# A change to a kernel

A Trainium2 kernel in raw Bass. Each change is traced through the code before it is run; then its result is given, and at the end why.

## The inputs

From the reference program:

~~~python
D_MODEL = 1024
BATCH = 1
SEQ = 512
DEPTH = 1
DEC_BATCH = 8
DEC_SEQ = 8
PAST_LEN = 2048
PAGE_SIZE = 128
ROPE_THETA = 500000.0
EPS = 1e-6
H_A = 8
HKV_A = 2
DH_A = 64
ROT_A = DH_A // 4
H_IDX = 4
D_IDX = 64
ROT_IDX = D_IDX // 4
TOPK_MAX = 256
H_B = 8
DN_B = 64
DR_B = 32
DV_B = 64
D_CQ = 384
D_C = 256
PEER_HEADS = 8
N_KEYS = 128
N_EXPERTS = N_KEYS * N_KEYS
D_KEY = 128
PEER_TOPK = 16
Q_BLOCK = 128
PEER_BLOCK = 128
IN_WIDTHS = (H_A * DH_A, HKV_A * DH_A, HKV_A * DH_A, H_IDX * D_IDX, D_IDX, H_IDX, D_CQ, D_C, DR_B)
IN_OFFSETS = tuple(sum(IN_WIDTHS[:i + 1]) for i in range(len(IN_WIDTHS) - 1))
D_IN = sum(IN_WIDTHS)
D_MIX = H_A * DH_A + H_B * DV_B
kernel_name = "hymba_dsa_mla_peer_step"
_drawn_inputs = setup_inputs
def setup_inputs(seed: int = 0) -> dict:
    key = jax.random.key(seed)
    ks = jax.random.split(key, 32)
    f32 = jnp.float32
    n_pages = PAST_LEN // PAGE_SIZE
    n_used = DEC_BATCH * n_pages
    n_phys = n_used + max(1, n_used // 4)
    def nrm(k, shape, scale=1.0):
        return jax.random.normal(k, shape, f32) * scale
    def gain(k, d):
        return 1.0 + 0.05 * jax.random.normal(k, (d,), f32)
    page_table = jax.random.permutation(ks[7], n_phys)[:n_used].reshape(DEC_BATCH, n_pages).astype(jnp.int32)
    return {
        'x_prompt': nrm(ks[0], (BATCH, SEQ, D_MODEL)),
        'x_sample': nrm(ks[1], (DEC_BATCH, DEC_SEQ, D_MODEL)),
        'cache_a_k': nrm(ks[2], (n_phys, PAGE_SIZE, HKV_A, DH_A)),
        'cache_a_v': nrm(ks[3], (n_phys, PAGE_SIZE, HKV_A, DH_A)),
        'cache_a_kidx': nrm(ks[4], (n_phys, PAGE_SIZE, D_IDX)),
        'cache_b_ckv': nrm(ks[5], (n_phys, PAGE_SIZE, D_C)),
        'cache_b_kpe': nrm(ks[6], (n_phys, PAGE_SIZE, DR_B)),
        'page_table': page_table,
        'g_norm_mix': gain(ks[8], D_MODEL),
        'w_in': nrm(ks[9], (D_MODEL, D_IN), D_MODEL ** -0.5),
        'g_q_a': gain(ks[10], DH_A),
        'g_k_a': gain(ks[11], DH_A),
        'g_k_idx': gain(ks[12], D_IDX),
        'g_cq': gain(ks[13], D_CQ),
        'w_uq': nrm(ks[14], (D_CQ, H_B * (DN_B + DR_B)), D_CQ ** -0.5),
        'g_ckv': gain(ks[15], D_C),
        'w_uk': nrm(ks[16], (D_C, H_B * DN_B), D_C ** -0.5),
        'w_uv': nrm(ks[17], (D_C, H_B * DV_B), D_C ** -0.5),
        'g_q_b': gain(ks[18], DN_B + DR_B),
        'g_k_b': gain(ks[19], DN_B + DR_B),
        'w_out': nrm(ks[20], (D_MIX, D_MODEL), D_MIX ** -0.5),
        'g_norm_ffn': gain(ks[21], D_MODEL),
        'w_peer_q': nrm(ks[22], (D_MODEL, PEER_HEADS * D_KEY), D_MODEL ** -0.5),
        'peer_sub_keys': nrm(ks[23], (PEER_HEADS, 2, N_KEYS, D_KEY // 2), (D_KEY // 2) ** -0.5),
        'peer_u': nrm(ks[24], (N_EXPERTS, D_MODEL), D_MODEL ** -0.5),
        'peer_v': nrm(ks[25], (N_EXPERTS, D_MODEL), PEER_HEADS ** -0.5),
    }
def setup_inputs(seed=0):
    import zlib
    import numpy as np
    out = dict(_drawn_inputs(seed))
    spreads = {}
    factors = {'g_q_a': 3.614, 'g_cq': 3.957, 'g_q_b': 4.176, 'g_k_b': 3.906}
    for name, (base, spread) in spreads.items():
        noise = np.random.default_rng([zlib.crc32(name.encode()), seed]).standard_normal(out[name].shape)
        drawn = base * np.exp(spread * noise) if base else spread * noise
        out[name] = __import__('jax').numpy.asarray(drawn.astype(out[name].dtype))
    for name, factor in factors.items():
        out[name] = (out[name] * factor).astype(out[name].dtype)
    return out
~~~

## The kernel

This version passes the check below. Parts that the changes do not touch are left out, as marked.

~~~python
from contextlib import ExitStack
import concourse.bass as bass
from concourse import mybir
F32 = mybir.dt.float32
I32 = mybir.dt.int32
U32 = mybir.dt.uint32
ALU = mybir.AluOpType
ACT = mybir.ActivationFunctionType
AX = mybir.AxisListType.X
ds = bass.ds
P = 128
D = 1024
SEQ = 512
NB, NT = 8, 8
NTOK = NB * NT
PAST = 2048
PAGE = 128
NPG = PAST // PAGE
NPHYS = 160
HA, KVA, DH = 8, 2, 64
HI, DI = 4, 64
HB, DN, DR, DV = 8, 64, 32, 64
DQK = DN + DR
DCQ, DC = 384, 256
PH, NK, DK, TK = 8, 128, 128, 16
# ... lines 26 to 29 left out
NTILE = SEQ // P + 1
# ... lines 31 to 35 left out
G = HA // KVA
KTOP_P = min(256, SEQ // 4)
KTOP_S = min(256, (PAST + NT) // 4)
# ... lines 39 to 41 left out
def program(nc, a, o):
    ctx = ExitStack()
    with ctx:
# ... lines 45 to 102 left out
        work.at = qk_at
# ... lines 104 to 111 left out
        after = Region(KEPT_END, SIZE)
        w_out = after.view(KD, D)
        g_ffn = after.view(D)
        skT = after.view(PH, NK)
        iota16 = after.view(TK)
# ... lines 117 to 121 left out
        w_all = after.view(NB, HI * NT)
        PERS_END = after.at
        HBUF_AT = SIZE - 2 * D
        hbuf = Region(HBUF_AT, SIZE).view(2, D)
        att = Region(PERS_END, HBUF_AT)
        s_cur = att.view(2, SEQ)
# ... lines 128 to 134 stand in the diff
        w_diag = att.view(HI, NTOK)
        early = Region(OT_AT, att.at)
        ukT = early.view(4, DC)
        sk = early.view(PH * 2, DK // 2)
# ... lines 139 to 142 left out
        I_ROW_AT = late.at
        sel_s = late.view(NPG + 1, NTOK)
        oT_s = late.view(KD, P)
        i_row = Region(I_ROW_AT, late.at).view(PAST + NT)
        olT = late.view(2, HB, NTOK)
        experts = late.view(NTILE, P, dt=U32)
        gates = late.view(NTILE, P)
        acts = late.view(2, P)
        wts = late.view(2, P)
        accT = late.view(KD, P)
# ... lines 153 to 158 left out
        c_s = pages_of_c.view(NPG + 1, DC + 1)
        w_out_0 = Region(OT_AT, HBUF_AT).view(KD, SEQ)
        X_END = 14480
# ... lines 162 to 167 left out
        pe_s = mixer.view(NPG + 1, DR)
# ... lines 169 to 171 left out
        X = Region(0, X_END)
# ... lines 173 to 175 left out
        sv = X.view(PH, 2, TK)
        si = X.view(PH, 2, TK, dt=U32)
        sif = X.view(PH, 2, TK)
        SPK_AT = X.at
        s_pk = X.view(2 * PH, NK)
        cand = Region(SPK_AT, X_END).view(PH, TK * TK)
        hot = Region(SPK_AT, X_END).view(PH * TK, TK)
        cv = X.view(PH, TK)
        ci = X.view(PH, TK, dt=U32)
        ci2 = X.view(PH, TK, dt=U32)
        cif = X.view(2, PH, TK)
        esel = X.view(2, PH, TK)
        m_gate = X.view(PH)
        X = Region(0, X_END)
# ... lines 190 to 193 left out
        X = Region(0, X_END)
# ... lines 195 to 230 left out
        S = {n: sem(n) for n in (
# ... lines 232 to 238 left out
            "kidx_in0", "kidx_in1", "kidxT_made", "i_turned", "i_ready", "i_scored", "i_evac", "i_summed", "i_rows", "i_kept", "i_chosen", "i_back", "sel_made", "sel_kept",
# ... lines 240 to 244 left out
        def hold(eng, s, value):
            if value > 0:
                eng.wait_ge(s, value)
        def meet(eng, k):
            eng.drain()
            eng.sem_inc(all_here, 1)
            eng.wait_ge(all_here, 5 * k)
        NCONST = 16 * (12 + HA + KVA)
# ... lines 253 to 260 stand in the diff
        def tile_of(k):
            t = min(k // P, NTILE - 1)
            return t, k - t * P
        def fetch_u(k):
            return k + max(0, k - LAG)
        def fetch_v(m):
            return min(m + LAG + 1, NCOLS) + m
# ... lines 268 to 285 stand in the diff
            for name, first, last, marks in chain:
                assert first >= end, (name, first, end)
                end = last
                for j in range(marks):
                    plan[first + j * (last - first) // marks].append(name)
        def advance(k, parts):
            for name in plan[k]:
                if name in parts:
                    next(parts[name])
        def all_of(steps):
            for _ in steps:
                pass
        def over(parts):
            for name, part in parts.items():
                assert next(part, None) is None and sum(x.count(name) for x in plan) > 0, name
        def unit(n):
            blk, kind, i = UNITS[n]
            nk = (blk + 1) * P
            rows = slice(blk * P, nk)
# ... lines 305 to 310 left out
        def _(sp):
            sp.dma_start(ident[:], a["c_ident"]).then_inc(ident_in, 16)
            sp.dma_start(xall[:, 0:4, :], a["x_prompt"].rearrange("a (t p) d -> p (a t) d", p=P)).then_inc(x_in, 16)
            for half in range(2):
                sp.dma_start(xall[NTOK * half:NTOK * (half + 1), 4, :], a["x_sample"].rearrange("a t d -> (a t) d")).then_inc(x_in, 16)
# ... lines 316 to 327 left out
            sp.dma_start(g_ckv[:], row("g_ckv", DC)).then_inc(const_in, 16)
# ... lines 329 to 332 left out
            def store(t, dst):
                n = P if dst == "p" else NTOK
                for name, c0, w in (("a_k", OKA, 128), ("a_v", OVA, 128), ("a_kidx", OKI, DI), ("b_ckv", OCKV, DC), ("b_kpe", OKPE, DR)):
                    out = o[f"{dst}_{name}"]
                    rows = out[ds(t * P, P), :] if dst == "p" else out
                    sp.dma_start(rows, cur[0:n, c0:c0 + w]).then_inc(rows_out, 16)
            sp.sem_inc(rows_left, 1)
            with sp.Fori(0, NTILE - 1) as t:
# ... lines 341 to 343 left out
                sp.sem_inc(rows_left, 1)
# ... lines 345 to 347 left out
            sp.sem_inc(rows_left, 1)
            meet(sp, 1)
            def load_w_out(dst, c0, w):
                for k in range(KVA):
                    rows = a["w_out"][k * G * DH:(k + 1) * G * DH, c0:c0 + w].rearrange("(g d) n -> d g n", g=G)
                    sp.dma_start(dst[k * DH:(k + 1) * DH, 0:G, :], rows).then_inc(S["w_out_in"], 16)
# ... lines 354 to 359 left out
            sp.dma_start(iota16[:], a["c_iota16"]).then_inc(S["g_ffn_in"], 16)
# ... lines 361 to 382 left out
            def mixer_b(b):
                for q in range(NPG + 4):
                    yield
                    if q == NPG + 2 and b + 1 < NB:
# ... lines 387 to 390 left out
                for j in range(15):
                    if j in (10, 11, 12) and b + 1 < NB:
                        hold(sp, S["b_weighted"], 3 * b + j - 9)
# ... lines 394 to 401 stand in the diff
                yield
                for b in range(NB):
                    for j in range(MI):
                        if j == 4 and b + 2 < NB:
                            hold(sp, S["i_turned"], 4 * (b + 1))
                            load_kidx(b + 2)
                        yield
            def index_rows():
                for j in range(6):
                    if j == 5:
                        hold(sp, S["i_rows"], 5)
                        load_w_pq()
                    yield
            def a_init():
                hold(sp, S["a_made"], 1)
                load_k(0)
                yield
                load_v(0)
                yield
# ... lines 421 to 430 left out
            def latent():
                hold(sp, S["bo_kept"], NB)
                load_w_out(w_out_0, 0, SEQ)
                load_w_out(w_out_1, SEQ, SEQ)
                yield
                hold(sp, S["ao_kept"], NB)
                load_w_pq()
                yield
# ... lines 439 to 445 left out
            sp.wait_ge(S["b_made"], 1)
# ... lines 447 to 449 left out
            parts = {f"b{b}": mixer_b(b) for b in range(NB)}
# ... lines 451 to 453 left out
            for k in range(STEPS):
                advance(k, parts)
            over(parts)
            all_of(y_store(NTILE - 1))
            sp.wait_ge(S["y_out"], 16 * NTILE)
        @block.gpsimd
        def _(pool):
            meet(pool, 1)
            def fetch(f, table, t, n):
                r = f % NRING
                hold(pool, freed[r], f // NRING)
                pool.indirect_dma_start(ring[:, r, :], None, a[table], bass.IndirectOffsetOnAxis(ap=experts[:, t, n:n + 1], axis=0)).then_inc(landed[r], 16)
            pool.wait_ge(S["o_up"], 2 * 4)
            for k in range(NCOLS + LAG):
# ... lines 468 to 474 stand in the diff
        @block.scalar
        def _(act):
            sc = nc.scalar.activation
# ... lines 478 to 503 left out
            def project(t, following):
# ... lines 505 to 526 left out
                nc.scalar.activation(vb[:, ds(t, 1), :], ps[7][:].unsqueeze(1), ACT.Copy).then_inc(up_ready, 1)
# ... lines 528 to 547 left out
            for i in range(1, 4):
                act.wait_ge(S["idx_summed"], i)
                nk = (i + 1) * P
                for h in range(HI):
                    act.wait_ge(S["idx_scored"], HI * (i - 1) + h + 1)
                    sc(relus[:, h, 0:nk], ps[4 + h][:, 0:nk], ACT.Relu).then_inc(S["idx_relu"], 1)
            def prepare():
# ... lines 555 to 563 left out
                sc(q_pe[0:DR], qbT[DN:DQK, :, SAMP:SAMP + NTOK], ACT.Copy).then_inc(S["compact"], 1)
# ... lines 565 to 587 left out
            def norm(t, junk):
                hold(act, S["mixed"], 2 * t + 2)
                sc(junk, xall[:, t, :], ACT.Square, accum_out=stat[:, 40:41]).then_inc(S["f_sum"], 1)
# ... lines 591 to 593 left out
                sc(stat[:, 42:43], stat[:, 41:42], ACT.Sqrt).then_inc(S["f_root"], 1)
# ... lines 595 to 598 left out
            for n in range(NU):
# ... lines 600 to 604 left out
                def keep_p(m):
# ... lines 606 to 608 left out
                    sc(pT[:, m % 2, 0:w], ps[2 + m % 2][:, 0:w], ACT.Copy).then_inc(S["pT_ready"], 1)
# ... lines 610 to 619 left out
            def route(t, packed=False, started=False):
                if not started:
                    yield from norm(t, h2T[:].rearrange("p c k -> p (c k)"))
                yield
                act.wait_ge(S["h_turned"], t + 1)
                for j, bank in enumerate((3, 5)):
                    last = sc(h2T[:, 4 * j:4 * j + 4, :], ps[bank][:].rearrange("p (c k) -> p c k", c=4), ACT.Copy)
                last.then_inc(S["h2T"], 1)
                yield
                def keep_q(j, bank):
                    act.wait_ge(S["q_up"], 2 * t + j + 1)
# ... lines 631 to 637 stand in the diff
                    sc(s_pk[rows, x:x + 4, :], ps[bank][rows, :].rearrange("p (h k) -> p h k", h=4), ACT.Copy).then_inc(S["s_kept"], 1)
                for j in range(4):
                    yield
# ... lines 641 to 647 left out
                keep_s(1, 5)
                yield
                keep_s(2, 3)
# ... lines 651 to 666 stand in the diff
                    if 2 <= q <= NPG + 2:
                        n = n0 + q - 2
                        act.wait_ge(S["nope"], n + 1)
                        hold(act, S["reduced"], n - 1)
                        sc(sq_s[:, n % 2, :], ps[2][:], ACT.Square).then_inc(S["squared"], 1)
                    yield
                    if q <= NPG:
# ... lines 674 to 676 left out
                        sc(cT_s[:, n % 2, 0:2, :], ps[n % 2][:, 0:2 * P].rearrange("p (c k) -> p c k", c=2), ACT.Copy)
                        sc(cT_s[0:DR, n % 2, 2, :], ps[n % 2][0:DR, 2 * P:3 * P], ACT.Copy).then_inc(S["c_ready"], 1)
# ... lines 679 to 681 left out
                sc(norm_s[:], norm_s[:], ACT.Sqrt).then_inc(S["b_root"], 1)
# ... lines 683 to 685 left out
                sc(s_s[:], s_s[:], ACT.Exp, scale=DQK ** -0.5).then_inc(S["b_exped"], 1)
# ... lines 687 to 692 left out
            def index():
                yield
                yield
                act.wait_ge(S["kidxT_made"], 1)
                for b in range(NB):
                    for j in range(4):
                        yield
                        act.wait_ge(S["i_turned"], 4 * b + j + 1)
                        hold(act, S["i_scored"], b)
                        if j == 0:
                            sc(kidxT[0:DI, NPG, 0:NT], kiT_s[0:DI, b * NT:(b + 1) * NT], ACT.Copy)
                        sc(kidxT[0:DI, 4 * j:4 * j + 4, :], ps[3 + 2 * (j % 2)][0:DI, :].rearrange("p (g k) -> p g k", g=4), ACT.Copy).then_inc(S["i_ready"], 1)
                    for j in range(4):
                        yield
            def index_rows():
                for q in range(5):
                    yield
                    act.wait_ge(S["i_rows"], q + 1)
                    w = 4 * P if q < 4 else NT
                    sc(i_row[0:NTOK, 4 * P * q:4 * P * q + w], ps[3 + 2 * (q % 2)][0:NTOK, 0:w], ACT.Copy).then_inc(S["i_kept"], 1)
                yield
            def chosen_keys():
                yield
                yield
                act.wait_ge(S["i_back"], 2)
                sc(sel_s[:, 0:8, :], ps[3][:].rearrange("p (g t) -> p g t", g=8), ACT.Copy)
                sc(sel_s[:, 8:16, :], ps[5][:].rearrange("p (g t) -> p g t", g=8), ACT.Copy).then_inc(S["sel_kept"], 1)
                yield
                act.wait_ge(S["i_back"], 3)
                act.wait_ge(S["sel_made"], 1)
                sc(sel_s[0:NT, NPG, :], ps[3][0:NT, 0:NTOK], ACT.Copy).then_inc(S["sel_kept"], 1)
                yield
            def mixer_a(b):
# ... lines 726 to 732 left out
                for q, (g0, n) in enumerate(group_cols(NPG + 1, 4)):
# ... lines 734 to 737 left out
                    sc(kT_s[:, q % 2, 0:n, :], ps[3][:, 0:n * P].rearrange("p (g k) -> p g k", g=n), ACT.Copy).then_inc(S["k_ready"], 1)
# ... lines 739 to 742 left out
                sc(sa_s[:], sa_s[:], ACT.Exp, scale=DH ** -0.5).then_inc(S["a_exped"], 1)
# ... lines 744 to 746 left out
                for c in range(KVA):
                    r = slice(64 * c, 64 * c + 64)
                    last = sc(oT_s[r, 0:G, b * NT:(b + 1) * NT], ps[5][r, 32 * c:32 * c + 32].rearrange("p (g t) -> p g t", g=G), ACT.Copy)
                last.then_inc(S["ao_kept"], 1)
                yield
            def latent():
                yield
                act.wait_ge(S["v_lat"], 1)
                for j in range(4):
                    for c in range(2):
                        r = slice(64 * c, 64 * c + 64)
                        sc(oT_s[r, G + j, 0:NTOK], ps[3][r, P * j + 64 * c:P * j + 64 * c + 64], ACT.Copy)
                act.drain()
                sc(oT_s[:, :, NTOK:2 * NTOK], oT_s[:, :, 0:NTOK], ACT.Copy).then_inc(S["lat_kept"], 1)
                yield
# ... lines 762 to 769 stand in the diff
                hold(act, S["y_turned"], t)
                for j in range(2):
                    last = sc(accT[:, 4 * j:4 * j + 4, :], ps[6 + j][:].rearrange("p (c k) -> p c k", c=4), ACT.Copy)
                last.then_inc(S["accT"], 1)
            for k in range(STEPS):
                m = k - LAG
                if k % GRP == 1 and 1 < k <= NCOLS + 1:
                    j = k // GRP - 1
                    act.wait_ge(S["dotted"], j + 1)
                    t, n = tile_of(GRP * j)
                    sc(acts[:, t % 2, n:n + GRP], acts[:, t % 2, n:n + GRP], ACT.Gelu_apprx_tanh).then_inc(S["gelu"], 1)
                if 0 <= m < NCOLS:
                    t, n = tile_of(m)
                    if m % GRP == 0:
                        act.wait_ge(S["wts"], m // GRP + 1)
# ... lines 785 to 787 left out
                    sc(ring[:, r, :], ring[:, r, :], ACT.Copy, scale=wts[:, t % 2, n:n + 1]).then_inc(S["scaled_row"], 1)
# ... lines 789 to 793 left out
        def _(dve):
            v = nc.vector
            def settle():
                dve.drain()
# ... lines 798 to 812 left out
            def x_norm(t):
                hold(dve, x_sum, t + 1)
                v.tensor_scalar(stat[:, 1:2], stat[:, 0:1], 1.0 / D, EPS, ALU.mult, ALU.add).then_inc(x_mean, 1)
# ... lines 816 to 820 left out
            def project(t, following):
                hold(dve, tile_kept, t + 1)
                hold(dve, cur_ready, t + 1)
                at = 0
# ... lines 825 to 836 left out
                v.tensor_scalar(stat[:, 28:29], stat[:, 28:29], 1.0 / DC, EPS, ALU.mult, ALU.add).then_inc(cur_mean, 1)
# ... lines 838 to 840 left out
                heads = cur[:, 0:640].rearrange("p (h d) -> p h d", d=DH)
# ... lines 842 to 853 left out
                v.tensor_copy(kb[:, :, DN:DQK], cur[:, OKPE:OKPE + DR].unsqueeze(1).broadcast_to([P, HB, DR])).then_inc(cur_normed, 1)
# ... lines 855 to 866 left out
                v.tensor_scalar(stat[:, 32:48], stat[:, 32:48], 1.0 / DQK, EPS, ALU.mult, ALU.add).then_inc(up_mean, 1)
# ... lines 868 to 873 left out
                v.tensor_tensor(qb[:], qb[:], g_qk[:, 0:1, :].broadcast_to([P, HB, DQK]), ALU.mult).then_inc(up_normed, 1)
# ... lines 875 to 887 left out
            dve.sem_inc(S["idx_summed"], 1)
            rows = [sel[:, i - 1, 0:(i + 1) * P] for i in range(1, 4)]
            seen = [causal[:, 384 - i * P:384 - i * P + (i + 1) * P] for i in range(4)]
            for i in range(1, 4):
# ... lines 892 to 895 left out
                dve.sem_inc(S["idx_summed"], 1)
            def mix_add(t, banks):
                for j, bank in enumerate(banks):
                    dve.wait_ge(S["o_up"], 2 * t + j + 1)
                    x1 = xall[:, t, 512 * j:512 * j + 512]
                    v.tensor_tensor(x1, x1, ps[bank][:], ALU.add).then_inc(S["mixed"], 1)
            def norm(t):
                yield
                dve.wait_ge(S["f_sum"], t + 1)
                v.tensor_scalar(stat[:, 41:42], stat[:, 40:41], 1.0 / D, EPS, ALU.mult, ALU.add).then_inc(S["f_mean"], 1)
# ... lines 906 to 924 left out
            for n in range(NU):
# ... lines 926 to 940 left out
                if blk < 3:
                    v.match_replace(row_, stat[:, 8:16], row_, TAKEN)
                    if n % 16 == 15:
                        settle()
                        v.tensor_scalar(row_, row_, TAKEN, -NEG, ALU.is_equal, ALU.mult)
                        settle()
                        v.scalar_tensor_tensor(row_, row_, NEG, seen[blk + 1], ALU.add, ALU.add)
                if n == 26:
                    mix_add(0, (6, 7))
# ... lines 950 to 955 left out
            settle()
            out(NU - 1)
            def route(t):
# ... lines 959 to 965 stand in the diff
                    for x in range(n):
                        v.max(values(x)[:, 0:8], scores(x))
                        if x == half - 1:
# ... lines 969 to 971 left out
                    for x in range(n):
                        v.max_index(indices(x)[:, 0:8], values(x)[:, 0:8], scores(x))
                        if x == half - 1:
# ... lines 975 to 977 left out
                    for x in range(n):
                        v.match_replace(scores(x), values(x)[:, 0:8], scores(x), TAKEN)
                        if x == half - 1:
# ... lines 981 to 983 left out
                    for x in range(n):
                        v.max(values(x)[:, 8:16], scores(x))
                        if x == half - 1:
# ... lines 987 to 989 left out
                    for x in range(n):
                        v.max_index(indices(x)[:, 8:16], values(x)[:, 8:16], scores(x))
                        if x == half - 1:
# ... lines 993 to 1061 stand in the diff
                    if q == 0:
                        dve.wait_ge(S["pe_in"], 16 * (NPG + 1) * (b + 1))
                        v.tensor_tensor(pe_sq[:], pe_s[:], pe_s[:], ALU.mult).then_inc(S["pe_sq"], 1)
                        settle()
                        v.tensor_reduce(pe_norm[:], pe_sq[:], AX, ALU.add)
                        settle()
                    if q >= 3:
                        n = n0 + q - 3
                        dve.wait_ge(S["squared"], n + 1)
                        v.tensor_reduce(norm_s[:, q - 3, :], sq_s[:, n % 2, :].rearrange("p (h d) -> p h d", h=HB), AX, ALU.add).then_inc(S["reduced"], 1)
# ... lines 1072 to 1080 left out
                v.tensor_scalar(norm_s[:], norm_s[:], 1.0 / DQK, EPS, ALU.mult, ALU.add).then_inc(S["b_mean"], 1)
# ... lines 1082 to 1093 left out
                v.tensor_reduce(m_s[:], s_s[:].rearrange("p g c -> p c g"), AX, ALU.max).then_inc(S["bm_part"], 1)
# ... lines 1095 to 1103 left out
                v.tensor_tensor(s_s[:], s_s[:], ps[4][:, P:P + NTOK].unsqueeze(1).broadcast_to([P, NPG + 1, NTOK]), ALU.subtract).then_inc(S["b_centered"], 1)
# ... lines 1105 to 1109 left out
                v.tensor_scalar(o_s[0:NTOK, 0:DC], ps[4][0:NTOK, 0:DC], stat[0:NTOK, 21:22], None, ALU.mult).then_inc(S["bo_scaled"], 1)
# ... lines 1111 to 1113 left out
            def index():
                v.memset(kidxT[:, NPG, :], 0.0)
                settle()
                dve.sem_inc(S["kidxT_made"], 1)
                yield
                yield
                for b in range(NB):
                    for _ in range(6):
                        yield
                    dve.wait_ge(S["i_scored"], b + 1)
                    w = w_all[:, b:b + 1, :]
                    v.scalar_tensor_tensor(w_relu[:, 0:NPG, :], ps[3][:].rearrange("p (g x) -> p g x", g=NPG), 0.0, w.broadcast_to([P, NPG, HI * NT]), ALU.max, ALU.mult)
                    v.scalar_tensor_tensor(w_relu[:, NPG:, :], ps[5][:, 0:HI * NT].unsqueeze(1), 0.0, w, ALU.max, ALU.mult).then_inc(S["i_evac"], 1)
                    settle()
                    yield
                    v.tensor_reduce(i_all[:, :, b * NT:(b + 1) * NT], w_relu[:].rearrange("p g (h t) -> p g t h", h=HI), AX, ALU.add).then_inc(S["i_summed"], 1)
                    settle()
# ... lines 1131 to 1143 stand in the diff
                    v.match_replace(scores, stat[0:NTOK, 24:32], scores, TAKEN)
                    settle()
                    yield
            def chosen_keys():
                v.tensor_scalar(scores, scores, TAKEN, -NEG, ALU.is_equal, ALU.mult)
                settle()
                v.tensor_scalar(scores, scores, NEG, None, ALU.add)
                settle()
                v.tensor_tensor(news, news, new_rows[:], ALU.add).then_inc(S["i_chosen"], 1)
                yield
                yield
                dve.wait_ge(S["i_back"], 2)
                v.memset(sel_s[:, NPG, :], NEG).then_inc(S["sel_made"], 1)
                yield
                yield
            def a_init():
                dve.wait_ge(S["sel_kept"], 2)
                v.memset(k_s[:, NPG, :], 0.0)
                v.memset(v_s[:, NPG, :], 0.0)
                v.memset(q_blk[:], 0.0)
                settle()
                v.memset(v_s[:, :, P:P + 1], 1.0)
                settle()
                dve.sem_inc(S["a_made"], 1)
                yield
                yield
            def mixer_a(b):
                for j in range(12):
                    for i, (g0, g1) in enumerate(((0, 8), (8, 16), (16, 17))):
                        if j == (5, 9, 11)[i]:
# ... lines 1174 to 1176 left out
                            v.tensor_tensor(sa_s[:, g0:g1, :].rearrange("p g (h t) -> p g h t", h=HA),
                                            ps[5][:, 0:n * NTOK].rearrange("p (g h t) -> p g h t", g=n, h=HA), m, ALU.add).then_inc(S["a_evac"], 1)
                    yield
                settle()
                v.tensor_reduce(a_m[:], sa_s[:].rearrange("p g c -> p c g"), AX, ALU.max).then_inc(S["am_part"], 1)
# ... lines 1182 to 1190 left out
                v.tensor_tensor(sa_s[:], sa_s[:], ps[5][:, 0:NTOK].unsqueeze(1).broadcast_to([P, NPG + 1, NTOK]), ALU.subtract).then_inc(S["a_centered"], 1)
# ... lines 1192 to 1201 left out
            def mix_sample():
                yield
                yield
                yield
                mix_add(4, (3, 5))
                yield
            def y_add(t):
                yield
                dve.wait_ge(S["y_turned"], t + 1)
                for j, bank in enumerate((3, 5)):
                    n = P if t < NTILE - 1 else NTOK
                    x1 = xall[0:n, t, 512 * j:512 * j + 512]
                    last = v.tensor_tensor(x1, x1, ps[bank][0:n, :], ALU.add)
                last.then_inc(S["y_added"], 1)
                yield
                yield
# ... lines 1218 to 1226 stand in the diff
                    f = fetch_u(k)
                    r = f % NRING
                    dve.wait_ge(landed[r], 16 * (f // NRING + 1))
                    v.scalar_tensor_tensor(ring[:, r, :], ring[:, r, :], 1.0, hbuf[:, t % 2, :], ALU.mult, ALU.mult,
                                           accum_out=acts[:, t % 2, n:n + 1]).then_inc(freed[r], 1)
                    if k % GRP == GRP - 1:
                        settle()
                        dve.sem_inc(S["dotted"], 1)
                if k % GRP == 2 and 2 < k <= NCOLS + 2:
                    j = k // GRP - 1
                    t, n = tile_of(GRP * j)
                    dve.wait_ge(S["gelu"], j + 1)
                    v.tensor_tensor(wts[:, t % 2, n:n + GRP], acts[:, t % 2, n:n + GRP], gates[:, t, n:n + GRP], ALU.mult).then_inc(S["wts"], 1)
                advance(k, parts)
            over(parts)
            dve.wait_ge(S["accT"], NTILE)
            v.tensor_tensor(accT[:, :, 0:NTOK], accT[:, :, 0:NTOK], accT[:, :, NTOK:2 * NTOK], ALU.add).then_inc(S["accT_s"], 1)
            all_of(y_add(NTILE - 1))
        @block.tensor
        def _(pe):
# ... lines 1247 to 1391 left out
            def route(t, packed=False, started=False):
# ... lines 1393 to 1409 left out
                def score_keys(j, bank):
                    for x in range(4):
                        h, half = 4 * (j // 2) + x, j % 2
# ... lines 1413 to 1421 left out
                pe.wait_ge(S["s_kept"], 4 * t + 1)
                score_keys(2, 3)
                yield
                pe.wait_ge(S["s_kept"], 4 * t + 2)
# ... lines 1426 to 1432 left out
            def mixer_b(b):
                n0 = (NPG + 1) * b
                cols = slice(b * NT, (b + 1) * NT)
                for q in range(NPG + 4):
                    n = n0 + q
                    if q <= NPG:
# ... lines 1439 to 1448 left out
                        te.transpose(ps[n % 2][0:DR, 2 * P:3 * P], pe_s[:, q, :], ident[:]).then_inc(S["c_turned"], 1)
# ... lines 1450 to 1491 left out
            def index():
                yield
                yield
                for b in range(NB):
                    pe.wait_ge(S[f"kidx_in{b % 2}"], 16 * NPG * (b // 2 + 1))
                    hold(pe, S["i_evac"], b)
                    for q in range(4):
                        hold(pe, S["i_ready"], 4 * b + q - 1)
                        for g in range(4):
                            last = te.transpose(ps[3 + 2 * (q % 2)][0:DI, g * P:(g + 1) * P], kidx[b % 2][:, 4 * q + g, :], ident[:])
                        last.then_inc(S["i_turned"], 1)
                        yield
                    yield
                    pe.wait_ge(S["i_ready"], 4 * (b + 1))
                    q = qi_s[0:DI, :, b * NT:(b + 1) * NT]
                    for g in range(NPG + 1):
                        dst = (ps[3][:, g * 32:g * 32 + 32] if g < NPG else ps[5][:, 0:32]).rearrange("p (h t) -> p h t", h=HI)
                        last = te.matmul(dst, kidxT[0:DI, g, :], q, start=True, stop=True)
                    last.then_inc(S["i_scored"], 1)
                    yield
                    yield
                    yield
            def index_rows():
                pe.wait_ge(S["i_summed"], NB)
                for q, (g0, n) in enumerate(group_cols(NPG + 1, 4)):
                    hold(pe, S["i_kept"], q - 1)
                    for g in range(n):
                        last = te.transpose(ps[3 + 2 * (q % 2)][0:NTOK, g * P:(g + 1) * P], i_all[:, g0 + g, :], ident[:])
                    last.then_inc(S["i_rows"], 1)
                    yield
                yield
            def chosen_keys():
                yield
                pe.wait_ge(S["i_chosen"], 1)
                pe.wait_ge(S["s_kept"], 4 * 3)
                for q in range(2):
                    for g in range(8):
                        last = te.transpose(ps[3 + 2 * q][:, g * NTOK:(g + 1) * NTOK], i_row[0:NTOK, (8 * q + g) * P:(8 * q + g + 1) * P], ident[0:NTOK, 0:NTOK])
                    last.then_inc(S["i_back"], 1)
                yield
                pe.wait_ge(S["sel_kept"], 1)
                te.transpose(ps[3][0:NT, 0:NTOK], news_of(), ident[0:NTOK, 0:NTOK]).then_inc(S["i_back"], 1)
                yield
                yield
# ... lines 1536 to 1585 left out
            def latent():
                pe.wait_ge(S["bo_kept"], NB)
                pe.wait_ge(S["ao_kept"], NB)
                for j in range(4):
                    for c in range(2):
                        last = te.matmul(ps[3][:, j * P:(j + 1) * P], w_uv[:, c, j * P:(j + 1) * P], olT[:, c, 2 * j:2 * j + 2, :].rearrange("p h t -> p (h t)"), start=(c == 0), stop=(c == 1))
                last.then_inc(S["v_lat"], 1)
                yield
                yield
            def mix_sample():
                pe.wait_ge(S["lat_kept"], 1)
                for j, (bank, w) in enumerate(((3, w_out_0), (5, w_out_1))):
                    pe.wait_ge(S["w_out_in"], 48 * 3)
                    for c in range(KD):
                        last = te.matmul(ps[bank][:], oT_s[:, c, :], w[:, c, :], start=(c == 0), stop=(c == KD - 1))
                        if c == 3:
                            yield
                    last.then_inc(S["o_up"], 1)
                    yield
            def y_turn(t):
                n = P if t < NTILE - 1 else NTOK
                if t < NTILE - 1:
                    pe.wait_ge(S["accT"], t + 1)
# ... lines 1609 to 1616 stand in the diff
                    last = te.transpose(ps[3 + 2 * (c // 4)][0:n, (c % 4) * P:(c % 4 + 1) * P], accT[:, c, 0:n], ident[:])
                last.then_inc(S["y_turned"], 1)
                yield
                yield
                yield
            parts = {f"b{b}": mixer_b(b) for b in range(NB)}
            parts.update({f"a{b}": mixer_a(b) for b in range(NB)})
            parts.update({f"r{t}": route(t, packed=t == 4) for t in range(1, NTILE)})
            parts.update({f"y{t}": y_turn(t) for t in range(4)})
            parts.update(idx=index(), rows=index_rows(), sel=chosen_keys(), lat=latent(), mixS=mix_sample())
            for k in range(STEPS):
                m = k - LAG - 1
# ... lines 1629 to 1653 left out
def shape_constants():
# ... lines 1655 to 1659 left out
    def rope(n_rot):
        half = n_rot // 2
# ... lines 1662 to 1688 left out
~~~

## The check

Each version is built for the chip and then run in the instruction-level simulator with its race detector on. The run must end, and the outputs must be finite and agree with the reference within bounds. A version can fail by a data race, a semaphore race, a deadlock, NaN or inf, wrong values, a read of memory that it has not written, or a refusal by the build. The simulator fills memory that was never written with NaN and refuses most reads of bytes that still belong to an earlier tile. The race detector takes semaphore waits and drains, with what follows from them, as order. Queue order serves between TensorE's matmuls and transposes, except in the row-tile case below; on another engine it does not order a compute instruction's write after an earlier compute instruction's read, whatever the distance. It also counts as data races, when nothing orders them, two engines on one PSUM bank and 32-partition quadrant, reads included; two matmuls from different row tiles of one tiling mode into one bank and quadrant; and two Pool instructions in which different Q7 cores both read or both write the same 16 partitions, the cores being counted from each operand's start partition. A wait on an engine's compute instruction covers its earlier compute instructions. Most reads of SBUF or PSUM bytes last written under another tensor's name are refused, padding included.

## Change 1, to the kernel above

~~~diff
--- before.py
+++ after.py
@@ -128,7 +128,7 @@
         p_cur = att.view(2, SEQ)
         pT = att.view(2, SEQ)
         o_blk = att.view(2, KD, P)
-        assert KTOP_P == P
+        assert KTOP_P == P and KTOP_S == 8 * 32
         sel = att.view(3, SEQ)
         OT_AT = att.at
         oT = att.view(4, KD, P)
@@ -253,8 +253,8 @@
         UNITS = [(blk, kind, i) for blk in range(4) for kind in "ba" for i in range(8)]
         NU = len(UNITS)
         LAST_B = max(n for n, u in enumerate(UNITS) if u[1] == "b")
-        LAG = 40
-        GRP = 32
+        LAG = 22
+        GRP = 16
         COLS = [P, P, P, P, P // 2]
         NCOLS = sum(COLS)
         STEPS = NCOLS + LAG + 4
@@ -268,18 +268,18 @@
         MB = 2 * (NPG + 4) + 15
         MA, MI, MR, MC = 22, 8, 19, 34
         C_PAGES = [(0, 6), (6, 12), (12, NPG + 1)]
-        chain_b = [(f"b{b}", 3 + 58 * b, 3 + 58 * (b + 1), MB) for b in range(NB)]
-        chain_a = [("r1", 0, 20, MR), ("c1", 20, 56, MC), ("idx", 57, 130, 2 + NB * MI), ("rows", 130, 136, 6), ("r2", 144, 160, MR), ("c2", 160, 192, MC),
-                   ("top0", 192, 226, 32), ("y0", 226, 229, 3), ("top1", 229, 262, 32), ("sel", 262, 266, 4), ("r3", 266, 280, MR), ("c3", 280, 306, MC),
-                   ("a_init", 306, 310, 2), ("y1", 310, 313, 3)]
-        at = 313
+        chain_b = [(f"b{b}", 24 + 55 * b, 24 + 55 * (b + 1), MB) for b in range(NB)]
+        chain_a = [("c0b", 0, 56, MC), ("r1", 56, 66, MR), ("c1", 66, 116, MC), ("idx", 116, 164, 2 + NB * MI), ("rows", 164, 170, 6),
+                   ("y0", 170, 173, 3), ("top0", 173, 188, 10), ("r2", 188, 196, MR), ("c2", 196, 246, MC), ("top1", 246, 260, 10),
+                   ("r3", 260, 268, MR), ("c3", 268, 312, MC), ("top2", 312, 370, 44), ("y1", 370, 372, 3), ("sel", 372, 376, 4), ("a_init", 376, 379, 2)]
+        at = 379
         for b in range(NB):
             if b == NB - 2:
-                chain_a.append(("y2", 428, 431, 3))
-                at = 431
-            chain_a.append((f"a{b}", at, at + 19, MA))
-            at += 19
-        chain_a += [("lat", 469, 472, 2), ("mixS", 476, 480, 4), ("r4", 484, 496, MR), ("c4", 496, 511, MC), ("y3", 128 * 4 + LAG + 3, 128 * 4 + LAG + 6, 3)]
+                chain_a.append(("y2", at, at + 2, 3))
+                at += 2
+            chain_a.append((f"a{b}", at, at + 12, MA))
+            at += 12
+        chain_a += [("lat", 478, 480, 2), ("mixS", 480, 484, 4), ("r4", 486, 496, MR), ("c4", 496, 511, MC), ("y3", 128 * 4 + LAG + 3, 128 * 4 + LAG + 6, 3)]
         plan = [[] for _ in range(STEPS)]
         for chain in (chain_b, chain_a):
             end = 0
@@ -394,8 +394,8 @@
                         load_c(b + 1, j - 10)
                     yield
             def index():
-                hold(sp, S["chosen"], 2)
-                hold(sp, S["f_exped"], 2)
+                hold(sp, S["chosen"], 3)
+                hold(sp, S["f_exped"], 3)
                 load_kidx(0)
                 yield
                 load_kidx(1)
@@ -468,7 +468,9 @@
                 if k < NCOLS:
                     t, n = tile_of(k)
                     if n == 0:
-                        pool.wait_ge(S["chosen"], t + 1)
+                        pool.wait_ge(S["chosen"], t + 1 + (t > 0))
+                    if k == P // 2:
+                        pool.wait_ge(S["chosen"], 2)
                     fetch(fetch_u(k), "peer_u", t, n)
                 if k >= LAG:
                     fetch(fetch_v(k - LAG), "peer_v", *tile_of(k - LAG))
@@ -631,7 +633,8 @@
                     sc(qpT[:, 4 * j:4 * j + 4, :], ps[bank][:].rearrange("p (h k) -> p h k", h=4), ACT.Copy).then_inc(S["q_kept"], 1)
                 def keep_s(j, bank):
                     act.wait_ge(S["routed"], 4 * t + j + 1)
-                    hold(act, S["chosen"], t)
+                    if t:
+                        hold(act, S["chosen"], t + 1)
                     rows, x = slice(0, P), 4 * j
                     if packed:
                         rows, x = slice(NTOK * (j // 2), NTOK * (j // 2) + NTOK), 4 * (j % 2)
@@ -651,16 +654,16 @@
                 yield
                 keep_s(3, 5)
                 yield
-            def gate(t, heads=PH):
+            def gate(count, h0=0, h1=PH):
                 for _ in range(MC - 3):
                     yield
-                act.wait_ge(S["f_centered"], t + 1)
-                sc(cv[:, 0:heads], cv[:, 0:heads], ACT.Exp).then_inc(S["f_exped"], 1)
+                act.wait_ge(S["f_centered"], count)
+                sc(cv[:, h0:h1], cv[:, h0:h1], ACT.Exp).then_inc(S["f_exped"], 1)
                 yield
                 yield
                 yield
             all_of(route(0, started=True))
-            all_of(gate(0))
+            all_of(gate(1, 0, PH // 2))
             def mixer_b(b):
                 n0 = (NPG + 1) * b
                 for q in range(NPG + 4):
@@ -762,8 +765,8 @@
             parts = {f"b{b}": mixer_b(b) for b in range(NB)}
             parts.update({f"a{b}": mixer_a(b) for b in range(NB)})
             parts.update({f"r{t}": route(t, packed=t == 4) for t in range(1, NTILE)})
-            parts.update({f"c{t}": gate(t, PH if t < 4 else PH // 2) for t in range(1, NTILE)})
-            parts.update(idx=index(), rows=index_rows(), sel=chosen_keys(), lat=latent())
+            parts.update({f"c{t}": gate(t + 2, 0, PH if t < 4 else PH // 2) for t in range(1, NTILE)})
+            parts.update(c0b=gate(2, PH // 2, PH), idx=index(), rows=index_rows(), sel=chosen_keys(), lat=latent())
             def take_sums(t):
                 f = fetch_v(sum(COLS[:t + 1]) - 1)
                 act.wait_ge(freed[f % NRING], f // NRING + 1)
@@ -959,7 +962,9 @@
                 yield from norm(t)
                 for _ in range(MR - 4):
                     yield
-            def choose_experts(t, heads=PH):
+            def choose_experts(t, h0=0, h1=PH):
+                heads = h1 - h0
+                count = t + (1 if t or h0 else 0) + 1
                 dve.wait_ge(S["s_kept"], 4 * t + 4)
                 def top16(values, indices, scores, n):
                     half = n // 2
@@ -993,69 +998,64 @@
                             yield
                     settle()
                     yield
-                where = [(4 * (x // 8) + x % 4, x // 4 % 2) for x in range(2 * heads)]
-                yield from top16(lambda x: sv[:, where[x][0], where[x][1], :], lambda x: si[:, where[x][0], where[x][1], :], lambda x: s_pk[:, x, :], 2 * heads)
-                v.tensor_tensor(cand[:, 0:heads].rearrange("p h (i j) -> p h i j", i=TK), sv[:, 0:heads, 0, :].unsqueeze(3).broadcast_to([P, heads, TK, TK]),
-                                sv[:, 0:heads, 1, :].unsqueeze(2).broadcast_to([P, heads, TK, TK]), ALU.add)
-                yield
-                v.tensor_copy(sif[:, 0:heads], si[:, 0:heads])
-                settle()
-                yield
-                yield from top16(lambda x: cv[:, x, :], lambda x: ci[:, x, :], lambda x: cand[:, x, :], heads)
-                v.tensor_scalar(ci2[:, 0:heads], ci[:, 0:heads], TK - 1, None, ALU.bitwise_and)
-                v.tensor_scalar(ci[:, 0:heads], ci[:, 0:heads], 4, None, ALU.logical_shift_right)
-                settle()
-                yield
-                v.tensor_copy(cif[:, 0, 0:heads], ci[:, 0:heads])
-                v.tensor_copy(cif[:, 1, 0:heads], ci2[:, 0:heads])
+                where = [(4 * (x // 8) + x % 4, x // 4 % 2) for x in range(2 * PH)]
+                yield from top16(lambda x: sv[:, where[x + 2 * h0][0], where[x + 2 * h0][1], :], lambda x: si[:, where[x + 2 * h0][0], where[x + 2 * h0][1], :], lambda x: s_pk[:, x + 2 * h0, :], 2 * heads)
+                v.tensor_tensor(cand[:, h0:h1].rearrange("p h (i j) -> p h i j", i=TK), sv[:, h0:h1, 0, :].unsqueeze(3).broadcast_to([P, heads, TK, TK]),
+                                sv[:, h0:h1, 1, :].unsqueeze(2).broadcast_to([P, heads, TK, TK]), ALU.add)
+                yield
+                v.tensor_copy(sif[:, h0:h1], si[:, h0:h1])
+                settle()
+                yield
+                yield from top16(lambda x: cv[:, h0 + x, :], lambda x: ci[:, h0 + x, :], lambda x: cand[:, h0 + x, :], heads)
+                v.tensor_scalar(ci2[:, h0:h1], ci[:, h0:h1], TK - 1, None, ALU.bitwise_and)
+                v.tensor_scalar(ci[:, h0:h1], ci[:, h0:h1], 4, None, ALU.logical_shift_right)
+                settle()
+                yield
+                v.tensor_copy(cif[:, 0, h0:h1], ci[:, h0:h1])
+                v.tensor_copy(cif[:, 1, h0:h1], ci2[:, h0:h1])
                 settle()
                 yield
                 for half in range(2):
-                    place = cif[:, half, 0:heads].rearrange("p h k -> p (h k)").unsqueeze(2).broadcast_to([P, heads * TK, TK])
-                    v.tensor_tensor(hot[:, 0:heads * TK], place, iota16[:].unsqueeze(1).broadcast_to([P, heads * TK, TK]), ALU.is_equal)
+                    place = cif[:, half, h0:h1].rearrange("p h k -> p (h k)").unsqueeze(2).broadcast_to([P, heads * TK, TK])
+                    v.tensor_tensor(hot[:, h0 * TK:h1 * TK], place, iota16[:].unsqueeze(1).broadcast_to([P, heads * TK, TK]), ALU.is_equal)
                     settle()
                     yield
-                    hot4 = hot[:, 0:heads * TK].rearrange("p (h k) j -> p h k j", h=heads)
-                    v.tensor_tensor(hot4, hot4, sif[:, 0:heads, half, :].unsqueeze(2).broadcast_to([P, heads, TK, TK]), ALU.mult)
+                    hot4 = hot[:, h0 * TK:h1 * TK].rearrange("p (h k) j -> p h k j", h=heads)
+                    v.tensor_tensor(hot4, hot4, sif[:, h0:h1, half, :].unsqueeze(2).broadcast_to([P, heads, TK, TK]), ALU.mult)
                     settle()
                     yield
-                    v.tensor_reduce(esel[:, half, 0:heads], hot4, AX, ALU.add)
+                    v.tensor_reduce(esel[:, half, h0:h1], hot4, AX, ALU.add)
                     settle()
                     yield
-                v.tensor_copy(m_gate[:, 0:heads], cv[:, 0:heads, 0:1].rearrange("p h a -> p (h a)"))
-                settle()
-                v.tensor_tensor(cv[:, 0:heads], cv[:, 0:heads], m_gate[:, 0:heads].unsqueeze(2).broadcast_to([P, heads, TK]), ALU.subtract).then_inc(S["f_centered"], 1)
-                yield
-                v.scalar_tensor_tensor(experts[:, t, 0:heads * TK].unsqueeze(1), esel[:, 0:1, 0:heads].rearrange("p a h k -> p a (h k)"), float(NK),
-                                       esel[:, 1:2, 0:heads].rearrange("p a h k -> p a (h k)"), ALU.mult, ALU.add)
+                v.tensor_copy(m_gate[:, h0:h1], cv[:, h0:h1, 0:1].rearrange("p h a -> p (h a)"))
+                settle()
+                v.tensor_tensor(cv[:, h0:h1], cv[:, h0:h1], m_gate[:, h0:h1].unsqueeze(2).broadcast_to([P, heads, TK]), ALU.subtract).then_inc(S["f_centered"], 1)
+                yield
+                v.scalar_tensor_tensor(experts[:, t, h0 * TK:h1 * TK].unsqueeze(1), esel[:, 0:1, h0:h1].rearrange("p a h k -> p a (h k)"), float(NK),
+                                       esel[:, 1:2, h0:h1].rearrange("p a h k -> p a (h k)"), ALU.mult, ALU.add)
                 settle()
                 dve.sem_inc(S["chosen"], 1)
                 yield
                 yield
-                dve.wait_ge(S["f_exped"], t + 1)
-                v.tensor_reduce(m_gate[:, 0:heads], cv[:, 0:heads], AX, ALU.add)
-                settle()
-                v.reciprocal(m_gate[:, 0:heads], m_gate[:, 0:heads])
-                settle()
-                v.tensor_tensor(gates[:, t, 0:heads * TK].rearrange("p (h k) -> p h k", h=heads), cv[:, 0:heads], m_gate[:, 0:heads].unsqueeze(2).broadcast_to([P, heads, TK]), ALU.mult)
-                settle()
-                yield
-            choosing = choose_experts(0)
+                dve.wait_ge(S["f_exped"], count)
+                v.tensor_reduce(m_gate[:, h0:h1], cv[:, h0:h1], AX, ALU.add)
+                settle()
+                v.reciprocal(m_gate[:, h0:h1], m_gate[:, h0:h1])
+                settle()
+                v.tensor_tensor(gates[:, t, h0 * TK:h1 * TK].rearrange("p (h k) -> p h k", h=heads), cv[:, h0:h1], m_gate[:, h0:h1].unsqueeze(2).broadcast_to([P, heads, TK]), ALU.mult)
+                settle()
+                yield
+            choosing = choose_experts(0, 0, PH // 2)
             for i in range(MC):
                 next(choosing)
-                if i == 4:
-                    mix_add(1, (6, 7))
-                if i == 8:
-                    mix_add(2, (0, 1))
-                if i == 12:
-                    mix_add(3, (2, 4))
-                if i == 14:
-                    v.memset(c_s[:, NPG, :], 0.0)
-                    v.memset(pe_s[:, NPG, :], 0.0)
-                    settle()
-                    v.memset(c_s[:, :, DC:DC + 1], 1.0)
-                    settle()
-                    dve.sem_inc(S["b_made"], 1)
+            for t, banks in ((1, (6, 7)), (2, (0, 1)), (3, (2, 4))):
+                mix_add(t, banks)
+            v.memset(c_s[:, NPG, :], 0.0)
+            v.memset(pe_s[:, NPG, :], 0.0)
+            settle()
+            v.memset(c_s[:, :, DC:DC + 1], 1.0)
+            settle()
+            dve.sem_inc(S["b_made"], 1)
             def mixer_b(b):
                 n0 = (NPG + 1) * b
                 for q in range(NPG + 4):
@@ -1131,13 +1131,12 @@
                     yield
             scores = i_row[0:NTOK, :]
             news = i_row[0:NTOK, PAST:PAST + NT]
-            def top_keys(first):
-                if first:
+            def top_keys(r0, r1):
+                if r0 == 0:
                     dve.wait_ge(S["i_kept"], 5)
                     v.tensor_tensor(news, news, new_rows[:], ALU.add)
                     settle()
-                assert KTOP_S // 8 == 32
-                for _ in range(16):
+                for _ in range(r0, r1):
                     v.max(stat[0:NTOK, 24:32], scores)
                     settle()
                     yield
@@ -1218,9 +1217,9 @@
             parts = {f"b{b}": mixer_b(b) for b in range(NB)}
             parts.update({f"a{b}": mixer_a(b) for b in range(NB)})
             parts.update({f"r{t}": route(t) for t in range(1, NTILE)})
-            parts.update({f"c{t}": choose_experts(t, PH if t < 4 else PH // 2) for t in range(1, NTILE)})
+            parts.update({f"c{t}": choose_experts(t, 0, PH if t < 4 else PH // 2) for t in range(1, NTILE)})
             parts.update({f"y{t}": y_add(t) for t in range(4)})
-            parts.update(idx=index(), top0=top_keys(True), top1=top_keys(False), sel=chosen_keys(), a_init=a_init(), mixS=mix_sample())
+            parts.update(c0b=choose_experts(0, PH // 2, PH), idx=index(), top0=top_keys(0, 5), top1=top_keys(5, 10), top2=top_keys(10, 32), sel=chosen_keys(), a_init=a_init(), mixS=mix_sample())
             for k in range(STEPS):
                 if k < NCOLS:
                     t, n = tile_of(k)
@@ -1609,8 +1608,10 @@
                 else:
                     pe.wait_ge(S["accT_s"], 1)
                 hold(pe, S["y_added"], t)
+                if t == 0:
+                    pe.wait_ge(S["i_kept"], 5)
                 if t == 1:
-                    pe.wait_ge(S["sel_kept"], 2)
+                    pe.wait_ge(S["s_kept"], 4 * 4)
                 if t == 2:
                     pe.wait_ge(S["ao_kept"], NB - 2)
                 for c in range(KD):
~~~

### Trace

**Step 1, hunks in order.**
1. The assert adds `KTOP_S == 8 * 32`.
2. `LAG` goes 40→22 and `GRP` 32→16. This moves ring indices, `dotted`, `gelu`, `wts` and STEPS.
3. Both chains are rescheduled: `c0b` added, `top` in three parts, `y0`, `y1`, `r3`, `c3`, `sel` moved.
4. SP `index` waits `chosen` 3 and `f_exped` 3.
5. Pool waits `chosen` at t + 1 + (t > 0), and 2 at k = 64.
6. ACT `keep_s` waits `chosen` t+1 for t > 0.
7. ACT `gate(count, h0, h1)`: cv head ranges, `f_centered`, `f_exped`.
8. ACT parts dictionary.
9. DVE `choose_experts(t, h0, h1)`: sv, si, s_pk, cand, hot, cv, ci, experts, gates. The three `mix_add` calls and the `b_made` memsets follow the first half.
10. `top_keys(r0, r1)`, on i_row and stat 24:32.
11. DVE parts.
12. PE `y_turn` waits: `i_kept` 5 for t = 0, `s_kept` 16 for t = 1.

**Step 2, assert.** KTOP_S = min(256, 2056 // 4 = 514) = 256 = 8 * 32, so the build accepts it. KTOP_P = 128 = P.

**Step 3, plan.** In chain_a each start is at or after the previous end. From 379 six mixers of 12 steps reach 451, `y2` takes 451 to 453, a6 and a7 end at 477, and `lat` starts at 478. `c4` ends at 511 and `y3` starts at 537. Chain_b runs 24 to 464. Marks against yields: one `top_keys` round has two yields, so 5, 5 and 22 rounds give 10, 10 and 44, as planned. `gate` yields 31 + 3 = 34 = MC. `choose_experts` loses no yield, and `top16` yields once at `x == half - 1` for n = 16, 8 or 4. The `over` check holds.

**Step 4, groups.** Does a weight exist before its use? Columns 0..15 are dotted at DVE step 15, gelu is at ACT step 17 (j=0), `wts` at DVE step 18, and the first scaling at m=0 is step 22, waiting `wts` 1. A middle trip: m=64 at step 86 needs `wts` 5, made at step 82. Last: dotted 36 at step 575, gelu at 577 (577 % 16 = 1, within NCOLS+1), `wts` at 578, m=560 at step 582. Tile sizes 128 and 64 divide by 16, so no group straddles a tile.

**Step 5, ring.** `fetch_u(k) = k + max(0, k - LAG)` and `fetch_v(m) = min(m+LAG+1, NCOLS) + m`. At k=22: u is 22, v_0 is 23, u_23 is 24, v_1 is 25. No index repeats. At the end v_553 is 576+553 = 1129, following u_575 = 1128. Pool's issue order is the same sequence. STEPS = 602 covers PE's m = 575 at step 598.

**Step 6, split of tile 0: do halves overwrite each other?** `cand` and `hot` share s_pk's bytes. s_pk holds 16 x 128 words. The first half reads x 0..7 (words 0..1023), then writes `cand[:, 0:4]`, 4 x 256 = words 0..1023, and `hot[:, 0:64]`, 64 x 16 words, the same range. The second half reads x 8..15, words 1024..2047, and writes the same upper range. ACT's x = 4*j puts heads 4..7 at x 8..15, matching `where[x + 2 * h0]`. sv, si, sif, cv, ci, cif, esel and m_gate are separate head slices. The halves are disjoint.

**Step 7, shapes.** `cif[:, half, h0:h1]` flattens to heads*16 contiguous elements. `experts[:, t, 64:128].unsqueeze(1)` is [P,1,64], as are both esel operands. All stay in SBUF on DVE with the dtypes of before.

**Step 8, counters.** `chosen` becomes 1 (first half), 2 (second), 3, 4, 5, 6 for tiles 1..4. Pool for tile 1 waits 3 and for tile 4 waits 6. `f_centered` runs the same way: gate counts are 1, 2, then t+2. DVE's `count` is 1 for (0,0), 2 for (0,4), 3 for t=1, 6 for t=4. They agree. `keep_s` at t=1 waits 2, meaning c0b's hot is finished; at t=4 it waits 5, tile 3.

**Step 9, Pool and the second half.** Columns 64..127 read experts written by c0b, which ends by DVE step 55. `if k == P // 2: pool.wait_ge(S["chosen"], 2)` precedes the u fetch; v fetches reach column 64 at k=86. Could this hang? DVE steps up to 55 need only columns fetched before k=64, so no cycle. The gates of column 64 are read at step 82, later on DVE after a `settle()`. For tile 4, chosen 6 comes by step 511 and Pool needs it at 512.

**Step 10, moved mix_add.** `chosen` 1 now precedes the additions from banks 6,7, 0,1 and 2,4. Does anyone reuse these banks early? PE accumulation of m=0 needs a scaled row, which needs `wts` 1 from DVE step 18, after `mix_add`. `mixer_b` needs pages that SP loads after `b_made`. ACT `norm(1)` holds `mixed` 4. The first half needs only `s_kept` 4 and `f_exped` 1, as before, so no wait becomes circular. Whether the ring lies over anything those moved instructions touch is in left-out lines; xall, c_s and pe_s are live beside the ring anyway.

**Step 11, hbuf.** r2 writes slot 0 at steps 188..196 after tile 0 ended at 127. r3 writes slot 1 from 260, after tile 1 ended at 255. r4 starts at 486, after 383. Each is later in DVE order with a `settle()` between, or needs a handshake with it.

**Step 12, banks 3 and 5 through the new order.** idx after c1: PE waits kidx, SP held `chosen` 3, and DVE had waited `s_kept` 8. y0 after rows: ACT's row reads close on `pe.wait_ge(S["i_kept"], 5)`. r2 after y0: normalization passes through DVE `f_mean`, issued after `y_add(0)`, and a wait covers earlier instructions; PE's own wait is left out, but its input depends on that value. r3 after r2: ACT's norm follows `keep_s`. y1 after r3: `s_kept` 16 covers all four copies. sel after y1: `i_chosen` comes from DVE after `y_add(1)`, closing DVE reads; the weaker `4 * 3` wait is covered by y1's 16. a0 after sel: `a_made` follows `sel_kept` 2 on DVE, and SP loads k only after it. y2 keeps `ao_kept` 6.

**Step 13, accT.** Tile 0 is taken near step 150 and turned at 170. Tile 1 near 278 holds `y_turned` 1 and is turned at 370. Tile 2 near 406 holds 2, turned at 451. Tile 3 near 534, turned at 537. No forward wait.

**Step 14, i_row and X.** i_row has 2056 words over sel_s (1088) and oT_s (1024), 2112 in all. It lives until step 376; sel_s is first written after `i_back` 2, and oT_s by a0 after 379. The selection keeps stat 24:32 across only its own yields; norm uses 40..43. kidx is loaded after c1 by `chosen` 3 and `f_exped` 3, the same point relative to c1 as the old 2 and 2. w_pq is reloaded in rows, before r2. k_s and v_s are set after c3 and sel.

**Step 15, weighing.** No fault has emerged. The riskiest new access is Pool's read of experts 64..127, closed by the wait at k = 64; next is y1 in banks 3 and 5, closed by `s_kept` 16. Remaining doubt lies in left-out waits and overlays. The forecast is a pass.

Verdict before the run: it passes the check (chance of passing: 82 in 100).

### Result

The version passed the check. It also gave the right result on a Trainium2 chip.

## Why change 1 passed

A near version failed with a data race:

~~~text
PsumBankConflict: PSUM bank conflict (core 0): PE WRITE(ps3) and the earlier Activation READ(ps3) both use PSUM bank 3, partitions 0-31, and nothing orders them: the earlier instruction is Activation instruction #727 and engine PE is only synchronized with Activation instructions through #726.
Prior Instruction I-15362 : ACT Activation wait:S[i_rows]>=5 out=[dt.float32@region_set+33252:[[44360, 64], [1, 8]]] in=[dt.float32@ps3_set:[[512, 64], [1, 8]], 0, 1, 0] func=ActivationFunctionType.Copy  update:S[i_kept]++1
[cut]
~~~

From that version to this one:

~~~diff
--- before.py
+++ after.py
@@ -1609,6 +1609,8 @@
                     pe.wait_ge(S["accT_s"], 1)
                 hold(pe, S["y_added"], t)
+                if t == 0:
+                    pe.wait_ge(S["i_kept"], 5)
                 if t == 1:
-                    pe.wait_ge(S["sel_kept"], 2)
+                    pe.wait_ge(S["s_kept"], 4 * 4)
                 if t == 2:
                     pe.wait_ge(S["ao_kept"], NB - 2)
~~~

The easiest place to break is the new order on banks 3 and 5. Chain_a now runs `("rows", 164, 170, 6)` straight into `("y0", 170, 173, 3)`. In `index_rows`, PE's last group is q = 4, in bank 3 + 2 * (4 % 2) = 3. ACT copies it out after `i_rows` 5 and raises `i_kept` to 5. PE's own `hold(pe, S["i_kept"], q - 1)` reaches only 3, and `y_turn(0)` then transposes `accT` into bank 3.

The added `pe.wait_ge(S["i_kept"], 5)` orders that write after the copy. Without it, the near version's message names this pair: a PE write to ps3 and ACT instruction #727, with PE synchronized only through #726. The deciding rule is the check's: two engines on one bank and quadrant, reads included, must be ordered. The PSUM page says such collisions raise an error on trn2.

In the earlier kernel `r2` and `c2` stood between `rows` and `y0`, and PE's `s_kept` waits in `route(2)` covered ACT's row copies.

The same hunk replaces `sel_kept` 2 for t = 1. With `sel` now after `y1` on PE, that wait needs transposes PE issues later, so the near version would likely have hung there (its message reports only the race). `s_kept` 16 instead covers ACT's reads for `r3`.

The trace in hindsight. The forecast was right. Step 12 decided it: it placed `y0` after `rows` and closed ACT's reads on `pe.wait_ge(S["i_kept"], 5)`, the line the near version lacks. Step 15 ranked the experts read first and `y1` next, leaving out `y0`, where the near version raced. Step 10 left the ring's overlay to unprinted lines, and step 12 rested partly on PE's unprinted wait in `route`; the clean run settles both for the check, and the chip result was right as well.

To carry over. When a schedule table reorders parts that share PSUM banks, check for each new neighbour pair that the writing engine waits for the last read of the preceding part. Check too that no kept wait now counts on a part moved behind it.
